# Mixer data movement: order of early K/V loads and of the first Q store, and output-projection inputs 5 to 7 rounded from PSUM or later in the loop

A Trainium2 kernel in raw Bass, reviewed for correctness before it was run.

## The reference

~~~python
import jax, jax.numpy as jnp
from jax import lax
import numpy as np
D_MODEL = 1024
BATCH = 1
SEQ = 512
DEPTH = 2
HEAD_DIM = 64
N_HEADS = D_MODEL // HEAD_DIM
ATTN_DIM = N_HEADS * HEAD_DIM
D_FF = 256 * ((8 * D_MODEL // 3 + 255) // 256)
ROPE_THETA = 10000.0
RMS_EPS = 1e-6
N_A_LAYERS = DEPTH // 2
N_B_LAYERS = DEPTH - N_A_LAYERS
MOBA_BLOCK = 256
MOBA_TOPK = 3
MOBA_Q_CHUNK = 16
DILATED_BRANCHES = ((128, 1), (512, 4), (2048, 16))
N_BRANCHES = len(DILATED_BRANCHES)
N_SUBLAYERS = 3
kernel_name = "yoco_moba_longnet_macaron_adaln"
def rms_norm(x, g):
    x32 = x.astype(jnp.float32)
    y = x32 * lax.rsqrt(jnp.mean(x32 * x32, axis=-1, keepdims=True) + RMS_EPS)
    return (y * g.astype(jnp.float32)).astype(x.dtype)
def modulate(h, shift, scale):
    return h * (1 + scale[:, None, :]) + shift[:, None, :]
def rope_tables(seq_len):
    inv = 1.0 / (ROPE_THETA ** (jnp.arange(0, HEAD_DIM, 2, dtype=jnp.float32) / HEAD_DIM))
    ang = jnp.arange(seq_len, dtype=jnp.float32)[:, None] * inv[None, :]
    return jnp.cos(ang), jnp.sin(ang)
def apply_rope(x, cos, sin):
    x32 = x.astype(jnp.float32)
    x1, x2 = jnp.split(x32, 2, axis=-1)
    c = cos[None, :, None, :]
    s = sin[None, :, None, :]
    return jnp.concatenate([x1 * c - x2 * s, x2 * c + x1 * s], axis=-1).astype(x.dtype)
def swiglu(h, w_gate, w_up, w_down):
    return (jax.nn.silu(h @ w_gate) * (h @ w_up)) @ w_down
def moba_attention(q, k, v):
    B, S, H, Dh = q.shape
    nb = -(-S // MOBA_BLOCK)
    Sp = nb * MOBA_BLOCK
    pad = ((0, 0), (0, Sp - S), (0, 0), (0, 0))
    q, k, v = jnp.pad(q, pad), jnp.pad(k, pad), jnp.pad(v, pad)
    scale = Dh ** -0.5
    kb = k.reshape(B, nb, MOBA_BLOCK, H, Dh)
    vb = v.reshape(B, nb, MOBA_BLOCK, H, Dh)
    k_mean = jnp.mean(kb.astype(jnp.float32), axis=2)
    gate = jnp.einsum('bshd,bnhd->bshn', q.astype(jnp.float32), k_mean)
    q_block = jnp.arange(Sp) // MOBA_BLOCK
    past = jnp.arange(nb)[None, :] < q_block[:, None]
    gate = jnp.where(past[None, :, None, :], gate, -jnp.inf)
    n_sel = min(MOBA_TOPK, max(nb - 1, 1))
    top_val, top_idx = lax.top_k(gate, n_sel)
    sel_valid = top_val > -jnp.inf
    kb_t = kb.transpose(0, 3, 1, 2, 4)
    vb_t = vb.transpose(0, 3, 1, 2, 4)
    n_chunks = Sp // MOBA_Q_CHUNK
    def to_chunks(t):
        return t.reshape(B, n_chunks, MOBA_Q_CHUNK, *t.shape[2:]).swapaxes(0, 1)
    b_ix = jnp.arange(B)[:, None, None, None]
    h_ix = jnp.arange(H)[None, None, :, None]
    in_blk = jnp.arange(MOBA_BLOCK)
    def chunk_fn(args):
        start, qc, idx, valid = args
        blk = start // MOBA_BLOCK
        k_own = lax.dynamic_slice_in_dim(k, blk * MOBA_BLOCK, MOBA_BLOCK, axis=1)
        v_own = lax.dynamic_slice_in_dim(v, blk * MOBA_BLOCK, MOBA_BLOCK, axis=1)
        q_pos = start + jnp.arange(MOBA_Q_CHUNK)
        k_pos = blk * MOBA_BLOCK + in_blk
        s_own = jnp.einsum('bqhd,bkhd->bqhk', qc, k_own).astype(jnp.float32) * scale
        causal = (k_pos[None, :] <= q_pos[:, None])[None, :, None, :]
        s_own = jnp.where(causal, s_own, -jnp.inf)
        k_sel = kb_t[b_ix, h_ix, idx]
        v_sel = vb_t[b_ix, h_ix, idx]
        s_sel = jnp.einsum('bqhd,bqhnkd->bqhnk', qc, k_sel).astype(jnp.float32) * scale
        s_sel = jnp.where(valid[..., None], s_sel, -jnp.inf)
        s_sel = s_sel.reshape(B, MOBA_Q_CHUNK, H, n_sel * MOBA_BLOCK)
        p = jax.nn.softmax(jnp.concatenate([s_own, s_sel], axis=-1), axis=-1).astype(v.dtype)
        p_own = p[..., :MOBA_BLOCK]
        p_sel = p[..., MOBA_BLOCK:].reshape(B, MOBA_Q_CHUNK, H, n_sel, MOBA_BLOCK)
        return (jnp.einsum('bqhk,bkhd->bqhd', p_own, v_own)
                + jnp.einsum('bqhnk,bqhnkd->bqhd', p_sel, v_sel))
    starts = jnp.arange(n_chunks, dtype=jnp.int32) * MOBA_Q_CHUNK
    out = lax.map(chunk_fn, (starts, to_chunks(q), to_chunks(top_idx), to_chunks(sel_valid)))
    out = out.swapaxes(0, 1).reshape(B, Sp, H, Dh)
    return out[:, :S]
def moba_mixer(h, w_qkv, w_o, cos, sin):
    B, S, _ = h.shape
    qkv = (h @ w_qkv).reshape(B, S, 3, N_HEADS, HEAD_DIM)
    q = apply_rope(qkv[:, :, 0], cos, sin)
    k = apply_rope(qkv[:, :, 1], cos, sin)
    v = qkv[:, :, 2]
    return moba_attention(q, k, v).reshape(B, S, ATTN_DIM) @ w_o
def to_strided(x, d):
    B, S = x.shape[:2]
    return x.reshape(B, S // d, d, *x.shape[2:]).swapaxes(1, 2).reshape(B * d, S // d, *x.shape[2:])
def from_strided(x, d, B):
    L = x.shape[1]
    return x.reshape(B, d, L, *x.shape[2:]).swapaxes(1, 2).reshape(B, L * d, *x.shape[2:])
def band_kv(t, n_dist):
    N, L = t.shape[:2]
    nb = -(-L // n_dist)
    tp = jnp.pad(t, ((0, 0), (n_dist, nb * n_dist - L), (0, 0), (0, 0)))
    tb = tp.reshape(N, nb + 1, n_dist, *t.shape[2:])
    return jnp.concatenate([tb[:, :-1], tb[:, 1:]], axis=2)
def band_attention(q, k_band, v_band, n_dist):
    N, L, H, Dh = q.shape
    nb = k_band.shape[1]
    qb = jnp.pad(q, ((0, 0), (0, nb * n_dist - L), (0, 0), (0, 0))).reshape(N, nb, n_dist, H, Dh)
    s = jnp.einsum('nbqhd,nbkhd->nbhqk', qb, k_band).astype(jnp.float32) * (Dh ** -0.5)
    a = jnp.arange(n_dist)[:, None]
    j = jnp.arange(2 * n_dist)[None, :]
    blk = jnp.arange(nb)[:, None, None]
    allowed = (j >= a) & (j <= a + n_dist) & (blk * n_dist + j >= n_dist)
    s = jnp.where(allowed[None, :, None], s, -jnp.inf)
    m = jnp.max(s, axis=-1, keepdims=True)
    p = jnp.exp(s - m)
    l = jnp.sum(p, axis=-1, keepdims=True)
    o = jnp.einsum('nbhqk,nbkhd->nbqhd', (p / l).astype(v_band.dtype), v_band)
    lse = (m + jnp.log(l))[..., 0]
    o = o.reshape(N, nb * n_dist, H, Dh)[:, :L]
    lse = lse.transpose(0, 1, 3, 2).reshape(N, nb * n_dist, H)[:, :L]
    return o, lse
def shared_kv_bands(h, w_kv, cos, sin):
    B, S, _ = h.shape
    kv = (h @ w_kv).reshape(B, S, N_BRANCHES, 2, N_HEADS, HEAD_DIM)
    bands = []
    for g, (window, dil) in enumerate(DILATED_BRANCHES):
        n_dist = window // dil
        k = apply_rope(kv[:, :, g, 0], cos, sin)
        v = kv[:, :, g, 1]
        bands.append((band_kv(to_strided(k, dil), n_dist), band_kv(to_strided(v, dil), n_dist)))
    return bands
def dilated_mixer(h, w_q, w_o, kv_bands, cos, sin):
    B, S, _ = h.shape
    q = apply_rope((h @ w_q).reshape(B, S, N_BRANCHES * N_HEADS, HEAD_DIM), cos, sin)
    q = q.reshape(B, S, N_BRANCHES, N_HEADS, HEAD_DIM)
    outs, lses = [], []
    for g, (window, dil) in enumerate(DILATED_BRANCHES):
        k_band, v_band = kv_bands[g]
        o, lse = band_attention(to_strided(q[:, :, g], dil), k_band, v_band, window // dil)
        outs.append(from_strided(o, dil, B))
        lses.append(from_strided(lse, dil, B))
    w = jax.nn.softmax(jnp.stack(lses, axis=0), axis=0).astype(h.dtype)
    o = jnp.einsum('gbsh,gbshd->bshd', w, jnp.stack(outs, axis=0))
    return o.reshape(B, S, ATTN_DIM) @ w_o
def setup_inputs(seed: int = 0) -> dict:
    key = jax.random.key(seed)
    ks = jax.random.split(key, 17)
    D, F = D_MODEL, D_FF
    def w(k, shape, fan_in, gain=1.0):
        return jax.random.normal(k, shape, jnp.float32) * (gain * fan_in ** -0.5)
    def norm_gain(k, shape):
        return 1.0 + 0.05 * jax.random.normal(k, shape, jnp.float32)
    return {
        "x": jax.random.normal(ks[0], (BATCH, SEQ, D), jnp.float32),
        "c": jax.random.normal(ks[1], (BATCH, D), jnp.float32),
        "ada_w": w(ks[2], (DEPTH, D, N_SUBLAYERS * 3 * D), D, 0.5),
        "ada_b": 0.02 * jax.random.normal(ks[3], (DEPTH, N_SUBLAYERS * 3 * D), jnp.float32),
        "norm_g": norm_gain(ks[4], (DEPTH, N_SUBLAYERS, D)),
        "ffn_w_gate": w(ks[5], (DEPTH, 2, D, F), D),
        "ffn_w_up": w(ks[6], (DEPTH, 2, D, F), D),
        "ffn_w_down": w(ks[7], (DEPTH, 2, F, D), F),
        "moba_w_qkv": w(ks[8], (N_A_LAYERS, D, 3 * ATTN_DIM), D),
        "moba_w_o": w(ks[9], (N_A_LAYERS, ATTN_DIM, D), ATTN_DIM),
        "kv_ada_w": w(ks[10], (D, 2 * D), D, 0.5),
        "kv_ada_b": 0.02 * jax.random.normal(ks[11], (2 * D,), jnp.float32),
        "kv_norm_g": norm_gain(ks[12], (D,)),
        "kv_w": w(ks[13], (D, N_BRANCHES * 2 * ATTN_DIM), D),
        "dil_w_q": w(ks[14], (N_B_LAYERS, D, N_BRANCHES * ATTN_DIM), D),
        "dil_w_o": w(ks[15], (N_B_LAYERS, ATTN_DIM, D), ATTN_DIM),
        "final_g": norm_gain(ks[16], (D,)),
    }
def reference(x, c, ada_w, ada_b, norm_g, ffn_w_gate, ffn_w_up, ffn_w_down,
              moba_w_qkv, moba_w_o, kv_ada_w, kv_ada_b, kv_norm_g, kv_w,
              dil_w_q, dil_w_o, final_g):
    B, S, D = x.shape
    cos, sin = rope_tables(S)
    c_act = jax.nn.silu(c)
    kv_bands = None
    for layer in range(DEPTH):
        if layer == N_A_LAYERS:
            kv_mod = (c_act @ kv_ada_w + kv_ada_b).reshape(B, 2, D)
            h_kv = modulate(rms_norm(x, kv_norm_g), kv_mod[:, 0], kv_mod[:, 1])
            kv_bands = shared_kv_bands(h_kv, kv_w, cos, sin)
        mod = (c_act @ ada_w[layer] + ada_b[layer]).reshape(B, N_SUBLAYERS, 3, D)
        h = modulate(rms_norm(x, norm_g[layer, 0]), mod[:, 0, 0], mod[:, 0, 1])
        x = x + 0.5 * mod[:, 0, 2][:, None, :] * swiglu(h, ffn_w_gate[layer, 0], ffn_w_up[layer, 0], ffn_w_down[layer, 0])
        h = modulate(rms_norm(x, norm_g[layer, 1]), mod[:, 1, 0], mod[:, 1, 1])
        if layer < N_A_LAYERS:
            y = moba_mixer(h, moba_w_qkv[layer], moba_w_o[layer], cos, sin)
        else:
            lb = layer - N_A_LAYERS
            y = dilated_mixer(h, dil_w_q[lb], dil_w_o[lb], kv_bands, cos, sin)
        x = x + mod[:, 1, 2][:, None, :] * y
        h = modulate(rms_norm(x, norm_g[layer, 2]), mod[:, 2, 0], mod[:, 2, 1])
        x = x + 0.5 * mod[:, 2, 2][:, None, :] * swiglu(h, ffn_w_gate[layer, 1], ffn_w_up[layer, 1], ffn_w_down[layer, 1])
    return rms_norm(x, final_g)
_drawn_inputs = setup_inputs
def setup_inputs(seed=0):
    import zlib
    import numpy as np
    out = dict(_drawn_inputs(seed))
    spreads = {}
    factors = {'ada_b': 2.789, 'norm_g': 3.48, 'kv_ada_b': 8.0, 'kv_norm_g': 8.0}
    for name, (base, spread) in spreads.items():
        noise = np.random.default_rng([zlib.crc32(name.encode()), seed]).standard_normal(out[name].shape)
        drawn = base * np.exp(spread * noise) if base else spread * noise
        out[name] = __import__('jax').numpy.asarray(drawn.astype(out[name].dtype))
    for name, factor in factors.items():
        out[name] = (out[name] * factor).astype(out[name].dtype)
    return out
~~~

## The kernel before

This version passed the check below.

Parts that the change does not touch are left out, as marked.

~~~python
from contextlib import ExitStack
import numpy as np
import concourse.bass as bass
from concourse import mybir
F32 = mybir.dt.float32
F32R = mybir.dt.float32r
BF16 = mybir.dt.bfloat16
ALU = mybir.AluOpType
ACT = mybir.ActivationFunctionType
P = 128
D = 1024
S = 512
F = 2816
HEADS = 16
HD = 64
EPS = 1e-6
KT = D // P
FT = F // P
TT = S // P
G = HEADS // 4
HALF = HD // 2
NB = 3
UNIT = 1024
PAIR = 256
DOWN_KS = (4, 4, 4, 4, 4, 2)
FULL_KS = (4, 4)
ADA_W = 1024
MASKED = -1e30
FAR = 3e38
FFN_UNITS = 2 * FT + 4 * len(DOWN_KS)
PHASES = (("ffn0", FFN_UNITS), ("mixA", 24), ("woA", 10), ("ffn1", FFN_UNITS), ("kv", 48),
# ... lines 32 to 38 left out
UNITS = _u
ADA_IN_FFN = {0: 2, 1: 8, 2: 14}
ADA_LOOPED = 5
ADA_BEFORE_PROD = ((0,), (2,), (4,), (6, 7))
ADA_AFTER_PROD = ((1,), (3,), (5,), ())
ADA_IN_DOWN = ((0, 1, 2), (3, 4, 5), (6, 7), ())
ADA_SLOTS = 4
FIRST_COLS = 2 * P
FIRST_ROWS = 4
FIRST_ON_PE = (0, 1, 2, 3)
FIRST_CHUNKS = ((0, 2), (4, 6), (8, 9), (10, 11), (12, 13), (14, 15))
FIRST_CHUNK_OF = (0, 0, 1, 1, 2, 3, 4, 5)
FIRST_ADDS = 2 * FIRST_ROWS * len(FIRST_CHUNKS)
FIRST_ORDER = (0, 2, 1, 3, 4, 6, 5, 7, 8, 9, 10, 11, 12, 13, 14, 15)
SQ_SLOT = (0, 1, 3, 4)
X_PARTS = 4
WARM_X, WARM_FIRST, WARM_COL = 36, 20, 6
SUB_BLOCK = (0, 3, 6, 11, 14, 17)
KV_BLOCK = 9
ADA_BLOCKS = 20
GAIN_KV, GAIN_FINAL = 6, 7
ROUND = {"ffn0": 0, "mixA": 1, "ffn1": 2, "kv": 3, "mixB": 4, "ffn3": 5, "final": 6}
STEPS, EARLY, PRE = 16, 4, 6
SUBSTEPS = {step: (2 * step + 6, 2 * step + 7) for step in range(4)} | {step: (step + 10,) for step in range(4, 14)}
FIRST_PRE = {"A": 8, "B": 10}
FIRST_SUBSTEPS = {"A": {0: (8,), 1: (9,)} | {step: SUBSTEPS[step] for step in range(2, 14)},
                  "B": {step: (step + 10,) for step in range(14)}}
SPLIT_HI = {0: 3, 2: 4, 5: 5, 9: 6, 13: 7}
SPLIT_LO = {1: 3, 3: 4, 6: 5, 10: 6, 15: 7}
READ_OUT = {"mixA": {1: ((0, 0),), 2: ((0, 1),), 7: ((1, 0),), 8: ((1, 1),), 15: ((2, 0), (2, 1))},
            "mixB": {1: ((0, 0),), 2: ((0, 1),), 7: ((1, 0),), 8: ((1, 1),), 14: ((2, 0), (2, 1))}}
ROT_HI = {"mixA": {4: 0, 10: 1}, "mixB": {4: 0, 10: 1, 15: 2}}
ROT_LO = {"mixA": {5: 0, 11: 1}, "mixB": {5: 0, 11: 1, 15: 2}}
X_FIRST = {"ffn0": 0, "woA": 4, "ffn1": 12, "ffn2": 16, "woB": 20, "ffn3": 28}
OUT_K = 6
OUT_N = OUT_K * P
OUT_PARTS = [(tile, (2 * j, 2 * j + 1)) for tile in range(2, KT) for j in range(OUT_K // 2)]
OUT_AHEAD = ((0, (0, 1)), (0, (2, 3)), (1, (0, 1, 2, 3)), (0, (4,)), (1, (4,)))
OUT_SUBSTEPS = {1: [(0, (5,)), (1, (5,))]}
OUT_SUBSTEPS |= {step: OUT_PARTS[2 * step - 4:2 * step - 2] for step in range(2, 7)}
OUT_SUBSTEPS |= {step: OUT_PARTS[step + 3:step + 4] for step in range(7, 15)}
OUT_HIGH = {0: 2, 1: 3, 3: 4, 5: 5, 7: 6, 8: 7, 12: 8, 15: 9}
OUT_LOW = {1: 2, 2: 3, 4: 4, 6: 5, 8: 6, 9: 7, 13: 8}
OUT_ADD = {1: 0, 2: 1, 4: 2, 5: 3, 7: 4, 9: 5, 12: 6}
OUT_IN = {13: (6,)}
OUT_BY_POOL = 5
OUT_IN_AHEAD = {"mixA": {10: (0,), 11: (1,), 12: (2,), 13: (3,), 14: (4,)}, "mixB": {11: (0, 1), 12: (2, 3), 13: (4,)}}
TAIL_BANK = {"woA": (0, 1, 2, 3, 4, 6, 5, 0), "woB": (0, 1, 2, 4, 5, 6, 7, 0)}
WARM_SUM = {"mixA": 10, "ffn1": 17, "kv": 10, "mixB": 10, "ffn3": 17, "final": 13}
WARM_ROOT, WARM_NORM = 6, 12
NEXT_ROWS = ((0, 1), (2, 3), (4, 5), (6, 7))
LATE = ("mixA", "kv", "mixB")
LATE_SPLIT = {"mixA": {1: 2, 5: 3}, "kv": {1: 2, 5: 3}, "mixB": {1: 2, 4: 3}}
LATE_ROWS = (6, 7)
FIRST_BANKS = (0, 1, 2, 3, 4, 7)
ROT_LATE = (0, None, 1)
def build(nc, x_t, c_col, ada_first, ada, ada_bias, gains, gate_up, down, mixa_w, kv_w, mixb_w, cos_t, sin_t,
          mask_a, mask_b, ident_in, out):
    with ExitStack() as ctx:
        def sem(name):
            return ctx.enter_context(nc.semaphore(name))
        def sb(stack, name, shape, dt=F32):
            return stack.enter_context(nc.sbuf_tensor(name, shape, dt))
# ... lines 102 to 160 left out
        ps = ctx.enter_context(nc.psum_tensor("ps", [P, 8, 512], F32))
# ... lines 162 to 169 left out
        O_BANK = {"A": 5, "B": 3}
        OT_BANK = {"A": 7, "B": 3}
        V_BANK = 4
        def scratch(name, shape):
            return nc.dram_tensor(name, shape, F32, kind="Internal").ap()
# ... lines 175 to 223 left out
        carrier = sem("carrier")
        def classes(ap):
            return ap.rearrange("p (c l) -> p c l", c=4)
        def by_class(ap):
            return ap.rearrange("p (l c) -> p c l", c=4)
        def h_count(name):
            order = ("ffn0", "mixA", "woA", "ffn1", "kv", "ffn2", "mixB", "woB", "ffn3")
            return KT * order.index(name)
# ... lines 232 to 243 left out
        def w_split_hi(act, u, slot, n=UNIT, first=False):
            act.wait_ge(w_landed[slot], u * 8 - slot * 8 + 16)
            if not first:
                act.wait_ge(unit_used, u - 1)
            nc.scalar.copy(w_hi[:, slot, 0:n], w_raw[:, slot, 0:n]).then_inc(w_hi_done, 1)
        def w_split_lo(eng, u, slot, n=UNIT):
            eng.wait_ge(w_hi_done, u + 1)
# ... lines 251 to 256 left out
        def pe_k_tile(bank, slot, k4, in_hi, in_lo, k, last_k):
# ... lines 258 to 261 left out
            return mm
        def pe_k_tile_v(bank, slot, k4, k, last_k, in_hi=h_hi, in_lo=h_lo):
            cols = slice(k4 * PAIR, (k4 + 1) * PAIR)
            for t in range(TT):
# ... lines 266 to 457 left out
        def pe_out_part(pe, name, part):
            tile, ks = part
            if ks[0] == 0:
                out_unit_ready(pe, name, tile)
                if tile < 3:
                    pe.wait_ge(pair_free, PAIR0[name] + (1 if tile < (2 if name == "woA" else 1) else 2))
                else:
                    pe.wait_ge(part_added, (0 if name == "woA" else KT) + tile - 2)
            for k in ks:
                if tile == 0 and k < OUT_BY_POOL:
                    pe.wait_ge(out_in_low, (0 if name == "woA" else OUT_BY_POOL) + k + 1)
                elif tile == 0:
                    pe.wait_ge(h_lo_done, h_count(name) + k + 1)
                cols = slice(k * P, (k + 1) * P)
                mm = three_passes(ps[:, tile % 3, :], w_hi[:, tile % 2, cols], w_lo[:, tile % 2, cols],
# ... lines 473 to 475 left out
        def pe_out_tail(pe, name, tile, k):
            slot, c = tile // 4, (tile % 4 * 2 + k - OUT_K) * P
            if k == OUT_K:
                if tile % 4 == 0:
                    out_unit_ready(pe, name, 8 + slot)
                if tile == 0:
                    pe.wait_ge(h_lo_done, h_count(name) + OUT_K + 1)
                scored = G * STEPS * (1 if name == "woA" else 2)
                if tile < 3:
                    pe.wait_ge(part_added, (0 if name == "woA" else KT) + (7, 8, 6)[tile])
                elif tile == KT - 1:
                    pe.wait_ge(x_first, X_FIRST[name] + 1)
# ... lines 488 to 493 left out
            elif tile == 0:
                pe.wait_ge(h_lo_done, h_count(name) + KT)
            mm = three_passes(ps[:, TAIL_BANK[name][tile], :], w_hi[:, slot, c:c + P], w_lo[:, slot, c:c + P],
                              h_hi[:, k, :], h_lo[:, k, :], k == OUT_K, k == KT - 1)
# ... lines 498 to 526 left out
        def pe_mixer(pe, name):
# ... lines 528 to 534 left out
            def substep(g, n):
# ... lines 536 to 569 left out
                elif n > 20 - 1 and not is_a and isinstance(g, int) and g == G - 1:
                    mm.then_inc(h_read, 1)
            def score(a, s):
                sl, i = (s // 4) % 2, s % 4
                if i == 0:
                    pe.wait_ge(k_landed, a * 512 + 128 * (hd0 + s // 4) + 128)
                    pe.wait_ge(q_landed, a * 256 + 64 * (hd0 + s // 4) + 64)
                    if s == 0 and not is_a:
# ... lines 578 to 620 left out
            def transpose_o(a, hp):
                pe.wait_ge(o_done, a * STEPS + st0 + (9 if hp == 0 else 16))
                pe.wait_ge(att_done, a * 2 + 2 * (st0 // STEPS) + hp + 1)
                for t in range(TT):
                    mm = nc.tensor.transpose(ps[:, OT_BANK[layer], t * P:(t + 1) * P],
                                             o_rows[:, t, hp * P:(hp + 1) * P], ident[:])
                mm.then_inc(ot_done, 1)
            def group(g, a, following):
                if a is None:
# ... lines 630 to 637 left out
                wo = "wo" + layer
                def early(n):
                    if following is not None:
                        substep(following, n)
# ... lines 642 to 766 left out
        NORMS = ("ffn0", "mixA", "ffn1", "kv", "ffn2", "mixB", "ffn3")
# ... lines 768 to 793 left out
        def late_high(act, name, n, col_n):
            act.wait_ge(col_ready, col_n)
            nc.scalar.activation(h_hi[:, n, :], x[:, n, :], ACT.Copy, scale=a_col[:, n:n + 1]).then_inc(late_hi_done, 1)
        def late_low(dve, name, n):
            dve.wait_ge(late_hi_done, KT * LATE.index(name) + n + 1)
# ... lines 799 to 829 left out
        def dve_norm(dve, name, r, block, gain_row, col_n):
# ... lines 831 to 840 left out
            def low(k):
                dve.wait_ge(h_hi_done, h0 + k + 1)
                nc.vector.scalar_tensor_tensor(out=view(to_lo[:, k, :]), in0=classes(tmp[:, 3 + k % 2, :]),
                                               scalar=mod[:, block, k:k + 1],
# ... lines 845 to 860 left out
        def dve_first(dve):
# ... lines 862 to 868 left out
            def low(k):
                dve.wait_ge(h_hi_done, k + 1)
                nc.vector.scalar_tensor_tensor(out=h_lo[:, k, :], in0=tmp[:, 3 + k % 2, :],
                                               scalar=mod[:, 0, k:k + 1], in1=h_hi[:, k, :].bitcast(F32),
# ... lines 873 to 915 left out
        def act_first(act):
# ... lines 917 to 925 left out
            for k in range(KT):
                act.wait_ge(xar_done, k + 1)
                nc.scalar.activation(h_hi[:, k, :], tmp[:, 3 + k % 2, :], ACT.Identity,
                                     bias=mod[:, 0, k:k + 1]).then_inc(h_hi_done, 1)
                if k in (3, 5):
                    w_split_hi(act, (k + 1) // 2, (k + 1) // 2 % 2)
# ... lines 932 to 937 left out
            for b in range(2):
                act.wait_ge(pair_free, b + 3)
                nc.scalar.copy(act_hi[:, b:b + 1, :], prod[:, b:b + 1, :]).then_inc(act_hi_done, 1)
            w_split_hi(act, 6, 0)
        def next_col(dve, block, gain_row, col_n):
# ... lines 943 to 949 left out
        def next_rows(dve, block, rows):
            h0 = h_count("ffn2")
            def low(k):
                dve.wait_ge(h_hi_done, h0 + k + 1)
                nc.vector.scalar_tensor_tensor(out=h_lo[:, k, :], in0=next_tmp[:, k % 2, :],
                                               scalar=mod[:, block, k:k + 1], in1=h_hi[:, k, :].bitcast(F32),
# ... lines 956 to 965 left out
        def next_high(act, block, rows):
            x0 = KT * NORMS.index("ffn2")
            for k in rows:
                act.wait_ge(xar_done, x0 + k + 1)
                nc.scalar.activation(h_hi[:, k, :], next_tmp[:, k % 2, :], ACT.Identity,
                                     bias=mod[:, block, k:k + 1]).then_inc(h_hi_done, 1)
        def act_norm(act, name, block):
            x0, view = KT * NORMS.index(name), by_class if name == "mixA" else classes
            to_hi = kv_h_hi if name == "kv" else h_hi
            for k in range(KT):
# ... lines 976 to 978 left out
                nc.scalar.activation(view(to_hi[:, k, :]), classes(tmp[:, 3 + k % 2, :]), ACT.Identity,
                                     bias=mod[:, block, k:k + 1]).then_inc(h_hi_done, 1)
                if name in LATE and k in LATE_SPLIT[name]:
                    n = LATE_SPLIT[name][k]
                    w_split_hi(act, UNIT0[name] + n, n % 2)
            if name in LATE:
                act.wait_ge(xar_done, x0 + KT)
                nc.scalar.copy(late_views(name)[0], rb).then_inc(rb_kept_done, 1)
                w_split_hi(act, UNIT0[name] + 4, 0)
        def split_sizes(ks, j):
# ... lines 989 to 1057 left out
        def act_ffn(act, f, r_next, late=None):
            name = f"ffn{f}"
            u0, p0 = UNIT0[name], PAIR0[name]
            def body(i, last=False):
                for b in range(2):
# ... lines 1063 to 1069 left out
                    t = slice(t, t + 1) if isinstance(t, int) else bass.ds(t, 1)
                    nc.scalar.copy(act_hi[:, t, :], prod[:, b:b + 1, :]).then_inc(act_hi_done, 1)
                    if not (last and b == 1):
                        w_split_hi(act, u + 4, 0)
# ... lines 1074 to 1079 left out
        def dve_ffn(dve, f, r_next, block, col_n, late=None):
# ... lines 1081 to 1083 left out
            def space_free():
                dve.wait_ge(k_stored, 16 * (4 if f == 1 else 16))
                dve.wait_ge(v_stored, 16 * (4 if f == 1 else 16))
                dve.wait_ge(q_stored, 16 * (16 if f == 3 else 4))
            if f == 3:
                space_free()
# ... lines 1090 to 1185 left out
        def rot_buffer(late):
            if late is None:
                return rot_st[:]
            return att[:, 4 - 4 * late:8 - 4 * late, :].bitcast(F32R).rearrange("p (a h) t -> p a h t", a=2)
        def rope_multiply(dve, x1, x2, rope_n, halves=(0, 1), early=False):
            if 0 in halves:
                dve.wait_ge(rope_done, rope_n)
# ... lines 1193 to 1217 left out
        def rot_high(act, n, busy, busy_n, late=None):
# ... lines 1219 to 1225 left out
            act.wait_ge(busy, busy_n)
            nc.scalar.copy(rot_buffer(late)[:, 0], rotated[:]).then_inc(rot_hi_done, 1)
        def rot_low(dve, n, late=None):
            st = rot_buffer(late)
            dve.wait_ge(rot_hi_done, n + 1)
            nc.vector.tensor_tensor(st[:, 1], rotated[:], st[:, 0].bitcast(F32),
                                    ALU.subtract).then_inc(rot_lo_done, 1)
        def rot_store(pool, n, dst, dst_sem, late=None):
            st = rot_buffer(late)
            pool.wait_ge(rot_lo_done, n + 1)
            pool.sem_inc(carrier, 1)
            pool.dma_start(dst.rearrange("a h p t -> p a h t"), st.bitcast(F32)).then_inc(dst_sem, 16)
        def v_part(half, part):
            return v_out[:, :, 2 * half:2 * half + 2, part, :].rearrange("p j t d -> p t j d")
        def v_ps(bank, half):
            return ps[:, bank + half, :].rearrange("p (t j d) -> p t j d", t=2, j=4)
        def v_high(act, bank, n, used):
            act.wait_ge(unit_used, used)
            act.wait_ge(v_stored, n * 16)
            for half in range(2):
                nc.scalar.copy(v_part(half, 0), v_ps(bank, half)).then_inc(v_hi_done, 1)
        def v_low(dve, bank, n, halves=(0, 1)):
            for half in halves:
# ... lines 1249 to 1251 left out
            if 1 in halves:
                op.then_inc(pair_free, 1)
        def v_store(pool, pair, dst):
            pool.wait_ge(pair_free, pair + 3)
            pool.sem_inc(carrier, 1)
# ... lines 1257 to 1265 left out
        def act_kv(act, block):
            u0, n0 = UNIT0["kv"], rope_before("kv") // 2
            def body(i, first=False):
# ... lines 1269 to 1278 left out
                for half in range(2):
                    for q in range(2):
                        nc.scalar.copy(v_both_part(q, half, 0), v_both_ps(q, half)).then_inc(v_hi_done, 1)
            for i, rows in enumerate(NEXT_ROWS):
                body(i, i == 0)
# ... lines 1284 to 1363 left out
        TABLES = {"mixA": 48, "kv": 80, "mixB": 128}
        def load_rows(sp, tile, dram, a, j, copy, part, landed, n_b=None):
            n_b = dram.shape[1] if n_b is None else n_b
            for half in range(2):
# ... lines 1368 to 1371 left out
        def head_free(sp, layer, a, j, done):
# ... lines 1373 to 1377 left out
            sp.wait_ge(done, (a * 4 + (0 if layer == "A" else HEADS) + j - 1) * 4 + 1)
        def load_k(sp, layer, a, j):
            if j == 0:
                sp.wait_ge(k_stored, (a + 1) * 16 if layer == "A" else 16 * 16)
            head_free(sp, layer, a, j, s_done)
            for copy in range(2):
                load_rows(sp, k_hi, dram_k[layer], a, j, copy, 0, k_landed)
                load_rows(sp, k_lo, dram_k[layer], a, j, copy, 1, k_landed)
        def load_v(sp, layer, a, j):
            if j == 0:
                sp.wait_ge(v_stored, (a + 1) * 16 if layer == "A" else 16 * 16)
# ... lines 1389 to 1399 left out
        def load_q(sp, layer, a, j):
            first = isinstance(a, int) and a == 0 and j == 0
            if layer == "A" and first:
                q_rows(sp, rot_st, rope_before("mixA") // 2 + 1, 0, q_landed)
                return
            if layer == "B" and j == 0:
                direct = (1, 2) if first else (2,)
                sp.wait_ge(q_stored, a * 48 + 64 + 48 - 16 * len(direct))
                head_free(sp, layer, a, j, s_done)
                for part in range(2):
                    load_rows(sp, q_st, dram_q[layer], a, j, part, part, q_landed, 3 - len(direct))
                for b in direct:
                    q_rows(sp, rot_buffer(ROT_LATE[b] if first else None),
                           a * 3 + rope_before("mixB") // 2 + b, b, q_direct)
                return
            if j == 0:
                sp.wait_ge(q_stored, (a + 1) * 16)
            elif j == 1 and layer == "B":
                sp.wait_ge(q_stored, a * 48 + 64 + 48)
            head_free(sp, layer, a, j, s_done)
            for part in range(2):
                load_rows(sp, q_st, dram_q[layer], a, j, part, part, q_landed)
        def mixer_bases(name):
            is_a = name[-1] == "A"
            return is_a, 1 if is_a else NB, 0 if is_a else HEADS, 0 if is_a else STEPS * G
        def sp_mixer(sp, name, weights):
            layer, u0 = name[-1], UNIT0[name]
            for j in range(3):
                w_dma(sp, u0 + j, j % 2, weights[j])
            load_tables(sp, name)
            w_dma(sp, u0 + 3, 1, weights[3])
            def group(g, a, gemm, attend):
                def unit(j):
                    if gemm:
                        w_dma(sp, g * 6 + u0 + j, j % 2, weights[g * 6 + j])
                early = not attend and layer == "B"
                loaded = layer == "B" and isinstance(a, int) and a == 0
                if early:
                    load_k(sp, layer, g, 0)
                    load_v(sp, layer, g, 0)
                unit(4)
                for j in range(3):
                    if early and j == 1:
                        load_k(sp, layer, g, 1)
                    if early and j == 2:
                        load_v(sp, layer, g, 1)
                    if attend and not (loaded and j == 0):
                        load_k(sp, layer, a, j + 1)
                    if j == 0:
                        unit(5)
                    if attend:
                        load_q(sp, layer, a, j + 1)
                    if attend and not (loaded and j == 0):
                        load_v(sp, layer, a, j + 1)
                    unit(6 + j)
                if gemm and layer == "A":
                    load_q(sp, layer, g, 0)
                    load_k(sp, layer, g, 0)
                    unit(9)
                    load_v(sp, layer, g, 0)
                elif gemm:
                    if not early:
                        load_k(sp, layer, g, 0)
                        load_v(sp, layer, g, 0)
                    unit(9)
                    load_q(sp, layer, g, 0)
            group(0, None, True, False)
            group(1, 0, True, True)
            with sp.Fori(2, G) as g:
                group(g, g - 1, True, True)
            a = G - 1
            for j, after_q, after_v in ((0, (), (28, 29)), (1, (30,), (31,)), (2, (32,), (33,))):
                load_k(sp, layer, a, j + 1)
                load_q(sp, layer, a, j + 1)
                for n in after_q:
                    w_dma(sp, u0 + n, n % 2, weights[n])
                load_v(sp, layer, a, j + 1)
                for n in after_v:
                    w_dma(sp, u0 + n, n % 2, weights[n])
        def act_mixer(act, name):
# ... lines 1480 to 1482 left out
            def rot(g, pair):
                first = isinstance(g, int) and g == 0
                if first and pair < 2 or first and not is_a:
                    rot_high(act, rope0 + pair, None, 0, ROT_LATE[pair])
                    return
                if is_a and isinstance(g, int) and g == 1 and pair == 0:
                    act.wait_ge(q_landed, 64)
                    rot_high(act, g * 2, q_stored, 16)
                    return
                if is_a:
# ... lines 1493 to 1504 left out
            def round_pt(a, s):
                w = (s % 4 + 1 if is_a else 6) * P
                act.wait_ge(t_done, a * STEPS + st0 + s + 1)
                nc.scalar.copy(pt_hi[:, s % 2, 0:w], pt_ps[:, 0:w]).then_inc(pt_hi_done, 1)
            def att_copy(a, hp):
                act.wait_ge(ot_done, a * 2 + 2 * (st0 // STEPS) + hp + 1)
                bank, n = OT_BANK[name[-1]], a * 2 + hp
                n = slice(n, n + 1) if isinstance(n, int) else bass.ds(n, 1)
                nc.scalar.copy(att[:, n, :], ps[:, bank:bank + 1, :]).then_inc(att_done, 1)
            def group(g, a, gemm, attend, early):
                def split(j):
                    if gemm:
                        out = isinstance(g, int) and g * 6 + j >= 6 * G
                        w_split_hi(act, g * 6 + u0 + j, j % 2, OUT_N if out else UNIT)
                if not attend:
# ... lines 1520 to 1522 left out
                    rot(g, 1)
                    split(7)
                    if is_a:
                        v_high(act, mixa_bank(g, 2), g, g * 6 + u0 + 6)
                        split(8)
                    else:
                        split(8)
                        rot(g, 2)
                    return
                for s in range(STEPS):
                    if s == (12 if is_a else 11):
                        att_copy(a, 0)
                    if s >= 1:
                        round_pt(a, s - 1)
                    exp(a, s)
                    if s in SPLIT_HI:
                        split(SPLIT_HI[s])
                    if gemm and s in ROT_HI[name]:
                        rot(g, ROT_HI[name][s])
                    if gemm and is_a and s == 14:
                        v_high(act, mixa_bank(g, 2), g, g * 6 + u0 + 6)
                    if not early:
                        for k in OUT_IN_AHEAD[name].get(s, ()):
                            act_out_in(act, "wo" + name[-1], k)
                round_pt(a, 15)
                if early:
                    split(8)
                att_copy(a, 1)
                if not early:
                    act_out_in(act, "wo" + name[-1], OUT_BY_POOL)
            group(0, None, True, False, True)
            groups(act, is_a, lambda g: group(g, g - 1, True, True, True))
            group(G - 1, G - 2, True, True, False)
            wo, a = "wo" + name[-1], G - 1
            for s in range(STEPS):
                if s == (12 if is_a else 11):
                    att_copy(a, 0)
                if s >= 1:
                    round_pt(a, s - 1)
                exp(a, s)
                for k in OUT_IN.get(s, ()):
                    act_out_in(act, wo, k)
                if s in OUT_HIGH:
                    act_out_high(act, wo, OUT_HIGH[s])
            round_pt(a, 15)
            act_out_last(act, wo)
        def out_view(name):
            return by_class if name == "woA" else classes
        def act_out_in(act, name, k):
            if name == "woA" and k in (0, 4):
                act.wait_ge(unit_used, UNIT0[name] - (1 if k == 0 else 0))
            elif k < OUT_BY_POOL and k % 2 == 0 and name == "woB":
                act.wait_ge(h_read, k // 2 + 1)
            if k >= OUT_K - 2:
                act.wait_ge(att_done, (0 if name == "woA" else KT) + k + 2)
            nc.scalar.copy(classes(h_hi[:, k, :]), out_view(name)(att[:, k, :])).then_inc(h_hi_done, 1)
        def act_out_high(act, name, n):
            w_split_hi(act, UNIT0[name] + n, n % 2, OUT_N if n < 8 else UNIT)
        def act_out_last(act, name):
            act.wait_ge(ot_done, KT if name == "woA" else 2 * KT)
            nc.scalar.copy(classes(h_hi[:, KT - 1, :]),
                           out_view(name)(ps[:, OT_BANK[name[-1]], :])).then_inc(h_hi_done, 1)
            act.wait_ge(h_hi_done, h_count(name) + KT)
            act.sem_inc(att_done, 1)
        def act_out_tail(act, name, r):
            u0 = UNIT0[name]
            act.wait_ge(stat_done, r)
            act.wait_ge(rope_done, 16 if name == "woA" else 64)
            for n in range(KT):
                act.wait_ge(x_first, X_FIRST[name] + n + 1)
                if n >= 3:
                    act.wait_ge(sum_done, n - 2 + 9 * (r - 1))
                nc.scalar.activation(tmp[:, n % 2 if n else 2, :], x[:, n, :], ACT.Square).then_inc(sq_done, 1)
                if n == 3:
                    w_split_hi(act, u0 + 10, 0)
            w_split_hi(act, u0 + 11, 1)
        def pool_out_in(pool, name, k):
            pool.wait_ge(h_hi_done, h_count(name) + k + 1)
            nc.gpsimd.tensor_tensor(classes(h_lo[:, k, :]), out_view(name)(att[:, k, :]),
                                    classes(h_hi[:, k, :].bitcast(F32)),
                                    ALU.subtract).then_inc(out_in_low, 1)
        def dve_out_in(dve, name, k, src=None):
            dve.wait_ge(h_hi_done, h_count(name) + k + 1)
            src = att[:, k, :] if src is None else src
            nc.vector.tensor_tensor(classes(h_lo[:, k, :]), out_view(name)(src),
                                    classes(h_hi[:, k, :].bitcast(F32)),
                                    ALU.subtract).then_inc(h_lo_done, k + 1 if k == OUT_BY_POOL else 1)
        def dve_out_low(dve, name, n):
            w_split_lo(dve, UNIT0[name] + n, n % 2, OUT_N if n < 8 else UNIT)
        def dve_out_add(dve, name, n):
# ... lines 1613 to 1615 left out
        def dve_out_tail(dve, name, r):
            u0 = UNIT0[name]
            dve_out_in(dve, name, KT - 1, ps[:, OT_BANK[name[-1]], :])
            def add_square(n):
                dve.wait_ge(sq_done, n + 8 * r + 1)
# ... lines 1621 to 1623 left out
            for n in range(KT):
                if n % 4 == 3:
                    dve.wait_ge(unit_used, u0 + 9 + n // 4)
                else:
                    dve.wait_ge(tile_done, (0 if name == "woA" else 6) + n - n // 4 + 1)
                if n == 0:
                    dve.wait_ge(part_added, KT if name == "woA" else 2 * KT)
                nc.vector.scalar_tensor_tensor(out=x[:, n, :], in0=ps[:, TAIL_BANK[name][n], :],
                                               scalar=g_col[:, n:n + 1], in1=x[:, n, :], op0=ALU.mult,
# ... lines 1633 to 1638 left out
        def dve_mixer(dve, name, g_block, col_n, stored):
# ... lines 1640 to 1684 left out
            def rot_n(g, pair):
                return g * (2 if is_a else 3) + rope0 // 2 + pair
            def group(g, a, gemm, attend, early):
                def split(j):
                    if gemm:
                        out = isinstance(g, int) and g * 6 + j >= 6 * G
                        w_split_lo(dve, g * 6 + u0 + j, j % 2, OUT_N if out else UNIT)
                if not attend:
                    for pair in range(3):
                        if pair == 0:
# ... lines 1695 to 1701 left out
                            split(5)
                            rot_low(dve, rot_n(g, 0), ROT_LATE[0])
                            continue
                        if pair == 2 and is_a:
# ... lines 1706 to 1714 left out
                        if pair == 1 or not is_a:
                            rot_low(dve, rot_n(g, pair), ROT_LATE[pair])
                    return
                first = isinstance(g, int) and g == 1
                if first:
                    read_out(g, 0, 0)
                    read_out(g, 0, 1)
                for s in range(STEPS):
                    negated_max(a, s)
                    if s in SPLIT_LO:
                        split(SPLIT_LO[s])
                    halves = READ_OUT[name].get(s, ()) if gemm and not (first and s <= 2) else ()
                    for pair, half in halves[:1]:
                        read_out(g, pair, half)
                    if s >= 1:
                        split_pt(a, s - 1)
                    for pair, half in halves[1:]:
                        read_out(g, pair, half)
                    if s >= 2:
                        o_scale(a, s - 2)
                    if gemm and s in ROT_LO[name]:
                        rot_low(dve, rot_n(g, ROT_LO[name][s]))
                split_pt(a, 15)
                o_scale(a, 14)
                o_scale(a, 15)
                if early:
                    split(8)
            group(0, None, True, False, True)
            groups(dve, is_a, lambda g: group(g, g - 1, True, True, True))
            group(G - 1, G - 2, True, True, False)
            wo, a = "wo" + name[-1], G - 1
            dve.wait_ge(mod_ready, g_block + 1)
            nc.vector.tensor_scalar(g_col[:], mod[:, g_block, :], 1.0, None, ALU.mult).then_inc(col_ready, 1)
            dve.wait_ge(col_ready, col_n)
            dve_out_in(dve, wo, OUT_BY_POOL)
            for s in range(STEPS):
                negated_max(a, s)
                if s in OUT_LOW:
                    dve_out_low(dve, wo, OUT_LOW[s])
                if s >= 1:
                    split_pt(a, s - 1)
                for k in OUT_IN.get(s, ()):
                    dve_out_in(dve, wo, k)
                if s >= 2:
                    o_scale(a, s - 2)
                if s in OUT_ADD:
                    dve_out_add(dve, wo, OUT_ADD[s])
            dve_out_add(dve, wo, 7)
            split_pt(a, 15)
            o_scale(a, 14)
            o_scale(a, 15)
        def pool_mixer(pool, name):
            layer = name[-1]
            is_a, nb, hd0, st0 = mixer_bases(name)
            p0, rope0 = PAIR0[name], rope_before(name)
            def group(g, last=False):
                for pair in range(3):
                    p = g * 3 + p0 + pair
                    if is_a and pair == 2:
                        if last:
                            out_low()
                        v_store(pool, p, dram_v["A"][g, 0])
                        continue
                    n = g * (2 if is_a else 3) + rope0 // 2 + pair
                    if last and pair == 2:
                        out_low()
                    first = isinstance(g, int) and g == 0
                    rope_add(pool, p, n, name if pair == 0 and first else None,
                             (1 if is_a else 1 + pair) if pair > 0 and first else None)
                    if not is_a:
                        if pair == 2:
                            pool.wait_ge(q_direct, g * 64 + 128)
                        if pair == 1 and first:
                            pool.wait_ge(q_stored, 64 + 16)
                        rot_store(pool, n, dram_q["B"][g, pair], q_stored,
                                  ROT_LATE[pair] if isinstance(g, int) and g == 0 else None)
                    elif isinstance(g, int) and g == 0:
                        dst, stored = ((dram_k, k_stored), (dram_q, q_stored))[pair]
                        rot_store(pool, n, dst["A"][g, 0], stored, ROT_LATE[pair])
                    elif pair == 0:
                        rot_store(pool, n, dram_q["A"][g, 0], q_stored)
                    else:
                        rot_store(pool, n, dram_k["A"][g, 0], k_stored)
            def out_low():
                for k in range(OUT_BY_POOL):
                    pool_out_in(pool, "wo" + layer, k)
            group(0)
            with pool.Fori(1, G - 1) as g:
                group(g)
            group(G - 1, True)
            w_split_lo(pool, UNIT0["wo" + layer] + 9, 1)
        block = ctx.enter_context(nc.Block())
        @block.sync
        def _(sp):
            sp.dma_start(c_in[:], c_col).then_inc(c_landed, 16)
            for n in range(X_PARTS):
                part = slice(n * KT // X_PARTS, (n + 1) * KT // X_PARTS)
                sp.dma_start(x[:, part, :], x_t[:, part, :]).then_inc(x_in[n], 16)
            first_w_dma(sp, 0)
            sp.dma_start(mod_bias[:], ada_bias).then_inc(consts_in, 16)
            sp.dma_start(gain[:], gains).then_inc(consts_in, 16)
            sp.dma_start(ident[:], ident_in).then_inc(consts_in, 16)
            for n, v in enumerate(FIRST_ORDER):
                first_dma(sp, v)
                if n in (3, 8, 12):
                    first_w_dma(sp, {3: 1, 8: 2, 12: 3}[n])
# ... lines 1821 to 1938 left out
def rope_tables():
    inv = (1.0 / (np.float32(10000.0) ** (np.arange(0, HD, 2, dtype=np.float32) / np.float32(HD)))).astype(np.float32)
    token = np.stack([np.arange(S), class_order()]).astype(np.float32)
    ang = np.tile(token[:, None, :] * inv[None, :, None], (1, 4, 1))
# ... lines 1943 to 1973 left out
def kernel(**inputs):
# ... lines 1975 to 2028 left out
    aps = [nc.dram_tensor(name, a.shape, mybir.dt.from_np(a.dtype), kind="ExternalInput").ap()
           for name, a in arrays.items()]
    out = nc.dram_tensor("out", (KT, P, S), F32, kind="ExternalOutput").ap()
# ... lines 2032 to 2037 left out
~~~

## The change

The change shortens the start of both attention mixers and the hand-over into the output projections. In the dilated mixer the K and V rows of the first two heads are fetched together, ahead of the next weight units. In the MoBA mixer the first Q store waits until the first K rows have landed, because head 0 takes its Q straight from SBUF. Attention tile 5 no longer goes through `att`: ScalarE and VectorE form its high and low parts directly from the transpose bank, as was already done for the last tile, and the low part of tile 6 moves one step later.

~~~diff
--- before.py
+++ after.py
@@ -1434,16 +1434,13 @@
                         w_dma(sp, g * 6 + u0 + j, j % 2, weights[g * 6 + j])
                 early = not attend and layer == "B"
                 loaded = layer == "B" and isinstance(a, int) and a == 0
                 if early:
-                    load_k(sp, layer, g, 0)
-                    load_v(sp, layer, g, 0)
+                    for j in range(2):
+                        load_k(sp, layer, g, j)
+                        load_v(sp, layer, g, j)
                 unit(4)
                 for j in range(3):
-                    if early and j == 1:
-                        load_k(sp, layer, g, 1)
-                    if early and j == 2:
-                        load_v(sp, layer, g, 1)
                     if attend and not (loaded and j == 0):
                         load_k(sp, layer, a, j + 1)
                     if j == 0:
                         unit(5)
@@ -1546,11 +1543,11 @@
                             act_out_in(act, "wo" + name[-1], k)
                 round_pt(a, 15)
                 if early:
                     split(8)
-                att_copy(a, 1)
-                if not early:
-                    act_out_in(act, "wo" + name[-1], OUT_BY_POOL)
+                    att_copy(a, 1)
+                else:
+                    act_out_bank(act, "wo" + name[-1], OUT_BY_POOL)
             group(0, None, True, False, True)
             groups(act, is_a, lambda g: group(g, g - 1, True, True, True))
             group(G - 1, G - 2, True, True, False)
             wo, a = "wo" + name[-1], G - 1
@@ -1564,9 +1561,9 @@
                     act_out_in(act, wo, k)
                 if s in OUT_HIGH:
                     act_out_high(act, wo, OUT_HIGH[s])
             round_pt(a, 15)
-            act_out_last(act, wo)
+            act_out_bank(act, wo, KT - 1)
         def out_view(name):
             return by_class if name == "woA" else classes
         def act_out_in(act, name, k):
             if name == "woA" and k in (0, 4):
@@ -1577,13 +1574,15 @@
                 act.wait_ge(att_done, (0 if name == "woA" else KT) + k + 2)
             nc.scalar.copy(classes(h_hi[:, k, :]), out_view(name)(att[:, k, :])).then_inc(h_hi_done, 1)
         def act_out_high(act, name, n):
             w_split_hi(act, UNIT0[name] + n, n % 2, OUT_N if n < 8 else UNIT)
-        def act_out_last(act, name):
-            act.wait_ge(ot_done, KT if name == "woA" else 2 * KT)
-            nc.scalar.copy(classes(h_hi[:, KT - 1, :]),
+        def act_out_bank(act, name, k):
+            if name == "woB" and k < OUT_K and k % 2 == 0:
+                act.wait_ge(h_read, k // 2 + 1)
+            act.wait_ge(ot_done, k + (1 if name == "woA" else KT + 1))
+            nc.scalar.copy(classes(h_hi[:, k, :]),
                            out_view(name)(ps[:, OT_BANK[name[-1]], :])).then_inc(h_hi_done, 1)
-            act.wait_ge(h_hi_done, h_count(name) + KT)
+            act.wait_ge(h_hi_done, h_count(name) + k + 1)
             act.sem_inc(att_done, 1)
         def act_out_tail(act, name, r):
             u0 = UNIT0[name]
             act.wait_ge(stat_done, r)
@@ -1745,21 +1744,22 @@
             wo, a = "wo" + name[-1], G - 1
             dve.wait_ge(mod_ready, g_block + 1)
             nc.vector.tensor_scalar(g_col[:], mod[:, g_block, :], 1.0, None, ALU.mult).then_inc(col_ready, 1)
             dve.wait_ge(col_ready, col_n)
-            dve_out_in(dve, wo, OUT_BY_POOL)
             for s in range(STEPS):
                 negated_max(a, s)
+                if s == 0:
+                    dve_out_in(dve, wo, OUT_BY_POOL, ps[:, OT_BANK[name[-1]], :])
                 if s in OUT_LOW:
                     dve_out_low(dve, wo, OUT_LOW[s])
                 if s >= 1:
                     split_pt(a, s - 1)
-                for k in OUT_IN.get(s, ()):
-                    dve_out_in(dve, wo, k)
                 if s >= 2:
                     o_scale(a, s - 2)
                 if s in OUT_ADD:
                     dve_out_add(dve, wo, OUT_ADD[s])
+                for k in OUT_IN.get(s - 1, ()):
+                    dve_out_in(dve, wo, k)
             dve_out_add(dve, wo, 7)
             split_pt(a, 15)
             o_scale(a, 14)
             o_scale(a, 15)
@@ -1773,8 +1773,11 @@
                     if is_a and pair == 2:
                         if last:
                             out_low()
                         v_store(pool, p, dram_v["A"][g, 0])
+                        if isinstance(g, int) and g == 0:
+                            pool.wait_ge(k_landed, 128)
+                            rot_store(pool, n, dram_q["A"][g, 0], q_stored)
                         continue
                     n = g * (2 if is_a else 3) + rope0 // 2 + pair
                     if last and pair == 2:
                         out_low()
@@ -1788,10 +1791,10 @@
                             pool.wait_ge(q_stored, 64 + 16)
                         rot_store(pool, n, dram_q["B"][g, pair], q_stored,
                                   ROT_LATE[pair] if isinstance(g, int) and g == 0 else None)
                     elif isinstance(g, int) and g == 0:
-                        dst, stored = ((dram_k, k_stored), (dram_q, q_stored))[pair]
-                        rot_store(pool, n, dst["A"][g, 0], stored, ROT_LATE[pair])
+                        if pair == 0:
+                            rot_store(pool, n, dram_k["A"][g, 0], k_stored, ROT_LATE[pair])
                     elif pair == 0:
                         rot_store(pool, n, dram_q["A"][g, 0], q_stored)
                     else:
                         rot_store(pool, n, dram_k["A"][g, 0], k_stored)
~~~

## The check

The check is the build for the chip, then a run in the instruction-level simulator with its race detector on. The run must end, and the outputs must be finite and agree with the reference within bounds. The ways it can end:

A. it passes
B. a data race: two accesses to the same memory (SBUF, PSUM or DRAM) that nothing orders, a PSUM bank conflict among them
C. a semaphore race: a wait that different increments can meet, or an increment or clear that is not ordered with a wait and can change what the wait sees
D. deadlock or hang: instructions wait on each other for ever, whether the build finds the cycle, the simulator stops, or the run times out
E. NaN or inf turns up in an output or on the way
F. wrong values: finite, but they differ from the reference by more than the check allows
G. a read of memory that was never written or still holds another tile's data, or an access out of bounds
H. the build refuses the kernel: no space, an operand or instruction that the hardware rules do not allow, or a check of the builder such as low-precision accumulation
I. the chip stops the program with an error

## The review, before the run

**Tile 5 from PSUM, counts.** `act.wait_ge(ot_done, k + (1 if name == "woA" else KT + 1))` gives 6 and 14 for k=5, and 8 and 16 for k=7. These equal the thresholds of the replaced `att_copy(2, 1)` and `act_out_last`. `att_done` still gains one: `transpose_o(3, 0)` wants 7 (15 in B), and `act_out_in` for k=6 wants 8 (16), as before. The `sem_inc` follows a wait on `h_hi_done >= h_count+6`, which exactly six copies (k=0..5) reach.

**Tile 5, reuse of the bank.** `att_done` now rises before VectorE has read the bank, so something else must hold PE back.
- `transpose_o(3, 0)` also waits for `o_done` up to `o_scale(3, 8)`, which follows the s=0 `dve_out_in` in VectorE order.
- In layer B, `O_BANK` and `OT_BANK` are both 3, so the value product of step (3,0) overwrites the bank. It consumes `split_pt(3, 0)`, issued at s=1, after that read. This holds if PE waits for the low part before its first pass. That code is not shown, but `pe_out_part` works that way.
- ScalarE and VectorE reads of the bank are serialised by `h_hi_done`, so they do not collide.

**h_hi/h_lo write-after-read.** For k=5 the release is the one k=4 already took: `unit_used` in A, `h_read >= 3` in B. The `k % 2 == 0` guard in `act_out_bank` never fires for 5 or 7. Safe.

**h_lo_done.** Increments stay 6, 1, 1. PE needs tile 0, k=5 in step 1. VectorE supplies it after `negated_max(3, 0)`, which needs only the score of step 0. Tile 6 moves to the end of s=14 and needs value product 12 and transpose 13. The tail starts after the parts that end at step 14, so no cycle is visible.

**First Q store in A, deadlock.** `n` keeps pair 1's value through the `continue`, and the buffer `rot_st` is the same as before. Pool waits for `k_landed >= 128`. That needs the K store (pair 0), `q_rows` (rope and rotation of pair 1) and the loads of `load_k("A", 0, 0)`, all independent of later Pool work. The V store is issued earlier, so `load_v` can proceed. The next head's K load waits for `s_done`, so 128 means exactly head 0.

**First Q store in A, DRAM order.** This place deserves the least trust.
- `load_q("A", 0, 0)` is direct and returns without waiting on `q_stored`.
- `load_q("A", 0, 1)` reads `dram_q["A"]`, and its visible code has no `q_stored` wait: `j == 0` is false and the `elif` is B only.
- Before, the Q store preceded the V store on the Pool queue, and SP waited for `v_stored`. Now it comes after the V store and after `k_landed`.
- ScalarE's `q_stored >= 16` comes at step 4, after exp (0,4) has already needed head 1's Q, so it orders nothing here.
- Unless the unshown lines of `head_free` or another engine carry the wait, only time separates store and load. The Trainium skill's DMA page says that queue order alone does not make a later reader safe, so the old version, which passed, plausibly had an ordering that is out of sight.
- In time, unit 11 precedes the load and needs unit 9 landed and split at step 1. That gives the 1 MB store several microseconds.

`rot_st` itself is safe: ScalarE still waits for `q_landed >= 64` and `q_stored >= 16` before overwriting it.

**Early K/V in B.** Heads 0 and 1 use different slots. The stored counts are waited for at j=0, and per-semaphore order is unchanged. All ffn2 matmuls are done before unit `u0+3` may load, so overlaid activation space is free. Both heads share `k_landed`. PE's wait for head 0 (2176) is unambiguous if `head_free` for B, a=0, j=1 orders the second load behind the first. It cannot be waiting for `s_done >= 65`, since the old version would have hung. Units 4 to 6 no longer stand between the two loads.

**Shapes and numerics.** `out_view` on the bank is the form already used for the last tile. Values skip one fp32 copy and are unchanged.

Chances: A 0.57, B 0.23, C 0.08, D 0.03, E 0.01, F 0.03, G 0.03, H 0.01, I 0.01.

Forecast: A

## The result

The version failed with a data race.

~~~text
RaceCondition: Single-core race (core 0)
READ(qa) without proper synchronization with prior op WRITE(qa) that updates q_stored to 16, but this READ only waited on q_stored >= 0. Both are SDMA packets (numbered per (queue, engine) ring, over the whole run, in the order their producers registered them): prior is packets on SWDGE queue 0 (qPoolDynamic) engines 0,1,2,3,4,5,6,7,8,9,10,11,12,13,14,15 (#2 on engine 0); current is packets on HWDGE queue of SP (qSPDynamicHW) engines 0,1,2,3,4,5,6,7,8,9,10,11,12,13,14,15 (#176 on engine 0): different DMA queues, and nothing but a waited semaphore orders packets across queues. Remedy: wait the  [cut]
Prior Instruction I-8182 :  PL DMACopy out=[dt.float32@qa_set:[[512, 128], [65536, 4], [1, 512]]] in=[dt.float32@rot_st_set:[[2048, 128], [512, 4], [1, 512]]] queue=qPoolDynamic mode=Copy oob_is_err=True cce_op=AluOpType.bypass single_packet=False ant_dge_precooked=False  update:S[q_stored]+=16
Current Instruction I-392 :  SP DMACopy wait:S[s_done]>=1 out=[dt.float32@q_st_set+1536:[[3072, 32], [1, 512]]] in=[dt.float32@qa_set+16384:[[512, 32], [1, 512]]] queue=qSPDynamicHW mode=Copy oob_is_err=True cce_op=AluOpType.bypass single_packet=False ant_dge_precooked=True  update:S[q_landed]+=16
~~~

## The repair

A later version passed the same check. Against the failing version:

~~~diff
--- before.py
+++ after.py
@@ -1410,18 +1410,20 @@
                     load_rows(sp, q_st, dram_q[layer], a, j, part, part, q_landed, 3 - len(direct))
                 for b in direct:
                     q_rows(sp, rot_buffer(ROT_LATE[b] if first else None),
                            a * 3 + rope_before("mixB") // 2 + b, b, q_direct)
                 return
             if j == 0:
                 sp.wait_ge(q_stored, (a + 1) * 16)
             elif j == 1 and layer == "B":
                 sp.wait_ge(q_stored, a * 48 + 64 + 48)
+            elif j == 1 and isinstance(a, int) and a == 0:
+                sp.wait_ge(q_stored, 16)
             head_free(sp, layer, a, j, s_done)
             for part in range(2):
                 load_rows(sp, q_st, dram_q[layer], a, j, part, part, q_landed)
         def mixer_bases(name):
             is_a = name[-1] == "A"
             return is_a, 1 if is_a else NB, 0 if is_a else HEADS, 0 if is_a else STEPS * G
         def sp_mixer(sp, name, weights):
             layer, u0 = name[-1], UNIT0[name]
             for j in range(3):
~~~

## Why

**The read.** The message's reader is an SP copy that waits on `s_done>=1`. Its source is `qa_set+16384`, and 16384 / 512 = row 32, the first of 32 rows. `head_free` for layer A, a=0, j=1 waits for (0*4 + 0 + 1 - 1)*4 + 1 = 1. The load is therefore `load_q(sp, "A", 0, 1)`, called in `group(1, 0, True, True)` on the loop's j=0 trip. It fetches the Q rows of the second head.

**The write.** The prior instruction is the Pool copy from `rot_st` to `qa` that raises `q_stored` to 16, the first Q store. After the change this is `rot_store(pool, n, dram_q["A"][g, 0], q_stored)` in the pair-2 branch of group 0, placed after `v_store` and behind `pool.wait_ge(k_landed, 128)`.

**No wait on `q_stored`.**
- SP's j=0 call for a=0 takes the direct path: `q_rows(sp, rot_st, ...)` and `return`. It never reaches `sp.wait_ge(q_stored, (a + 1) * 16)`.
- At j=1 the `if j == 0` test is false and the `elif` is for layer B only.
- `load_q` then loads after `head_free` alone. This is the message's "only waited on q_stored >= 0".

**Why the earlier version passed.** There the Q store was issued in pair 1, ahead of `v_store` in pair 2, on the same Pool queue. SP waits in `load_v("A", 0, 0)` for `v_stored` to reach 16, and that call precedes `load_q("A", 0, 1)` in SP order. The Trainium skill's DMA page says that a semaphore increment lands only after every earlier write from the same SDMA engine, and that a software-generated DMA has all 16 engines post it. A full `v_stored` therefore covered the Q store too. Once the Q store follows the V store, a `v_stored` of 16 says nothing about it.

**The new Pool wait does not help.** Pool's wait for `k_landed` at 128 delays the writer and holds no reader behind the store. The same count is one of the waits PE makes before it scores step 0, whose `s_done` releases the SP load. Writer and reader thus both become eligible behind one event, with no edge between them. ScalarE's `rot_high(act, g * 2, q_stored, 16)` comes at s=4, after `exp(0, 4)`. Score step 4 needs `q_landed` at 128, which this very load supplies, so that wait cannot order the load.

**The repair.** It adds one branch: `elif j == 1 and isinstance(a, int) and a == 0` with `sp.wait_ge(q_stored, 16)`.
- Layer B's j=1 is caught by the branch before it, so the new one acts in layer A only.
- The first Q store alone brings `q_stored` to 16: the second needs the rotation that ScalarE starts after its own wait for `q_stored` at 16, so 16 means exactly that store.
- Heads 2 and 3 of a=0 are loaded later in SP order and are covered as well.
- From a=1 on, the j=0 call already waits for (a + 1) * 16.
- No cycle arises: the store needs `k_landed` 128 from `load_k("A", 0, 0)`, which SP issues earlier.

The repair is a cure: the reader now waits for the full completion count of the write it reads. It is the only difference shown, and the later version passed. The other parts of the change (tile 5 from the bank, the early K and V loads in layer B, the later tile 6) stayed as they were and have nothing to do with the fault.

**Not settled.** No message names the edge that the checker credited in the earlier version; the `v_stored` account rests on the code order and the skill page. Moving the Q store back before `v_store` should also remove the race, but that was not run on this version. No run shows whether the load ever returned old bytes.

## On a chip

It could do harm: if the SP load overtakes the Pool store, head 1 of the first MoBA group, and perhaps a later head, can get stale Q rows from DRAM, which gives wrong values and no error. This rests on the DMA page of the Trainium skill, which lets only a waited completion semaphore order one DMA's read after another's write, and on the code; no chip run is shown, and timing may often hide it.

## The review in hindsight

The review found the exact pair of accesses, called it the place of least trust, and even ruled out ScalarE's wait at step 4. It still gave B only 0.23 and forecast A.

The step that went wrong is "so the old version, which passed, plausibly had an ordering that is out of sight." A visible ordering was in two facts that the review had stated: the Q store preceded the V store, and SP waited for `v_stored`. The review dismissed that edge by citing the rule about queue order. The edge was not bare queue order but the V store's waited semaphore, a strongly ordered write behind the Q store on all 16 engines, as the DMA page says. Seen that way, the change removed the only visible edge, and no hidden one had to be supposed.

The estimate of "several microseconds" for the store is no ordering and could not count against a race.

The checks of tile 5 and its bank, and of the early loads in layer B, are consistent with the later version passing with those parts unchanged.

## What to carry to other kernels

When a DMA is moved past another on its queue, list every reader that relied on the later one's semaphore to cover the earlier one, and give each a wait of its own. When a first trip takes a direct path and returns early, check that the waits it skips are not also the waits of the next trips. If the earlier version passed and one visible edge explains why, ask whether the change keeps that edge before supposing another; elapsed time does not replace it.
